# A change to a kernel

A Trainium2 kernel in raw Bass. Each change is traced through the code before it is run; then its result is given, and at the end why.

## The inputs

From the reference program:

~~~python
D_MODEL = 1024
BATCH = 1
SEQ = 1024
DEPTH = 1
DEC_BATCH = 1
DEC_SEQ = 512
PAST_LEN = 128
MIX_WIDTH = D_MODEL
HY_WIDTH = MIX_WIDTH // 2
ML_WIDTH = MIX_WIDTH - HY_WIDTH
ML_HEADS = 4
ML_HEAD_DIM = ML_WIDTH // ML_HEADS
ML_CHUNK = 64
HY_ORDER = 2
HY_EMB = 33
HY_BANDS = (HY_EMB - 1) // 2
HY_FILTER_HIDDEN = 64
HY_DECAY_TARGET = 1e-2
HY_FAST_DECAY_PCT = 0.3
HY_SLOW_DECAY_PCT = 1.5
HY_MAX_DECAY = math.log(HY_DECAY_TARGET) / HY_FAST_DECAY_PCT
HY_MIN_DECAY = math.log(HY_DECAY_TARGET) / HY_SLOW_DECAY_PCT
D_FF = 2816
EPS = 1e-6
OFF_Q = 3 * HY_WIDTH
OFF_K = OFF_Q + ML_WIDTH
OFF_V = OFF_K + ML_WIDTH
OFF_O = OFF_V + ML_WIDTH
OFF_G = OFF_O + ML_WIDTH
N_GATE = 4 * ML_HEADS
P_IN = OFF_G + N_GATE
CONV_CH = OFF_V
kernel_name = "hyena_mlstm_parallel_encoder"
F32 = jnp.float32
_drawn_inputs = setup_inputs
def setup_inputs(seed: int = 0) -> dict:
    key = jax.random.key(seed)
    ks = jax.random.split(key, 28)
    nrm = lambda k, shape, scale: jax.random.normal(k, shape, F32) * scale
    is_f = jnp.array([0.0, 1.0, 0.0, 1.0], F32)[None, :, None]
    gate_b = jnp.where(is_f > 0,
                       3.0 + 3.0 * jax.random.uniform(ks[5], (DEPTH, 4, ML_HEADS), F32),
                       0.1 * jax.random.normal(ks[6], (DEPTH, 4, ML_HEADS), F32)).reshape(DEPTH, N_GATE)
    return {
        "x_prompt": nrm(ks[0], (BATCH, SEQ, D_MODEL), 1.0),
        "x_sample": nrm(ks[1], (DEC_BATCH, DEC_SEQ, D_MODEL), 1.0),
        "norm1_g": 1.0 + nrm(ks[2], (DEPTH, D_MODEL), 0.02),
        "w_in": nrm(ks[3], (DEPTH, D_MODEL, P_IN), D_MODEL ** -0.5),
        "conv_w": nrm(ks[4], (DEPTH, 3, CONV_CH), 3 ** -0.5),
        "conv_b": nrm(ks[7], (DEPTH, CONV_CH), 0.02),
        "gate_b": gate_b,
        "filt_w1": nrm(ks[8], (DEPTH, HY_EMB, HY_FILTER_HIDDEN), HY_EMB ** -0.5),
        "filt_b1": nrm(ks[9], (DEPTH, HY_FILTER_HIDDEN), 0.1),
        "filt_freq1": 1.0 + nrm(ks[10], (DEPTH, HY_FILTER_HIDDEN), 0.1),
        "filt_w2": nrm(ks[11], (DEPTH, HY_FILTER_HIDDEN, HY_FILTER_HIDDEN), HY_FILTER_HIDDEN ** -0.5),
        "filt_b2": nrm(ks[12], (DEPTH, HY_FILTER_HIDDEN), 0.1),
        "filt_freq2": 1.0 + nrm(ks[13], (DEPTH, HY_FILTER_HIDDEN), 0.1),
        "filt_w3": nrm(ks[14], (DEPTH, HY_FILTER_HIDDEN, 2 * HY_ORDER * HY_WIDTH), HY_FILTER_HIDDEN ** -0.5),
        "hy_bias": nrm(ks[15], (DEPTH, HY_ORDER, HY_WIDTH), 0.1),
        "ml_norm_g": 1.0 + nrm(ks[16], (DEPTH, ML_WIDTH), 0.02),
        "w_out": nrm(ks[17], (DEPTH, MIX_WIDTH, D_MODEL), MIX_WIDTH ** -0.5),
        "norm2_g": 1.0 + nrm(ks[18], (DEPTH, D_MODEL), 0.02),
        "w_up": nrm(ks[19], (DEPTH, D_MODEL, 2 * D_FF), D_MODEL ** -0.5),
        "ffn_conv_w": nrm(ks[20], (DEPTH, 3, 2 * D_FF), 3 ** -0.5),
        "ffn_conv_b": nrm(ks[21], (DEPTH, 2 * D_FF), 0.02),
        "w_down": nrm(ks[22], (DEPTH, D_FF, D_MODEL), D_FF ** -0.5),
        "final_g": 1.0 + nrm(ks[23], (D_MODEL,), 0.02),
    }
def setup_inputs(seed=0):
    import zlib
    import numpy as np
    out = dict(_drawn_inputs(seed))
    spreads = {}
    factors = {'ml_norm_g': 8.0, 'norm2_g': 4.641, 'ffn_conv_b': 4.463, 'final_g': 2.894}
    for name, (base, spread) in spreads.items():
        noise = np.random.default_rng([zlib.crc32(name.encode()), seed]).standard_normal(out[name].shape)
        drawn = base * np.exp(spread * noise) if base else spread * noise
        out[name] = __import__('jax').numpy.asarray(drawn.astype(out[name].dtype))
    for name, factor in factors.items():
        out[name] = (out[name] * factor).astype(out[name].dtype)
    return out
~~~

## The kernel

This version passes the check below. Parts that the changes do not touch are left out, as marked.

~~~python
import math
from contextlib import ExitStack
import numpy as np
import concourse.bass as bass
from concourse import mybir
from concourse.alu_op_type import AluOpType as ALU
F32, F32R = mybir.dt.float32, mybir.dt.float32r
ACT = mybir.ActivationFunctionType
P = 128
D = 1024
KD = D // P
SEQS = [(0, 1024), (1024, 512)]
T = sum(n for _, n in SEQS)
TT = T // P
# ... lines 15 to 17 left out
HEADS, HD = 4, 128
# ... lines 19 to 21 left out
KF = FF // P
# ... lines 23 to 46 left out
        run = 1
# ... lines 48 to 63 left out
    def sb(self, name, shape, dt=F32):
        return self.ctx.enter_context(self.nc.sbuf_tensor(f"{self.name}_{name}", shape, dt))
# ... lines 66 to 88 left out
def norm_transpose(block, p, g, ident, ht_hi, ht_lo, bank, junk, x_dram=None, x_sb=None):
# ... lines 90 to 130 left out
    def _(dve):
        dve.memset(eps[:, :], EPS).then_inc(eps_set, 1)
        dve.wait_ge(gain_loaded, 16)
        def scale(k, b, turn, kind, before):
# ... lines 135 to 139 left out
            dve.scalar_tensor_tensor(xn[b][:, :], x_of(k, b), rstd[:, bass.ds(k, 1)], gain[:, :],
                                     ALU.mult, ALU.mult).then_inc(xn_ready, 1)
        def low(k, b, turn, kind, before):
            for h in range(2):
                dve.wait_ge(hi_ready, k * 2 + h + 1)
                dve.tensor_tensor(ht_lo[:, 4 * h:4 * h + 4, bass.ds(k * P, P)], bank[2 * b + h][:, :, :],
                                  ht_hi[:, 4 * h:4 * h + 4, bass.ds(k * P, P)].bitcast(F32),
                                  ALU.subtract).then_inc(lo_ready, 1)
# ... lines 148 to 173 left out
def add_neighbours(dve, u, acc, w_prev, w_next, half_step, done, k):
    for t0, n in SEQS:
        dve.scalar_tensor_tensor(u[:, t0 + 1:t0 + n], acc[:, t0:t0 + n - 1], w_prev, u[:, t0 + 1:t0 + n],
                                 ALU.mult, ALU.add).then_inc(half_step, 1)
    for s, (t0, n) in enumerate(SEQS):
        dve.wait_ge(half_step, k * 2 + s + 1)
        last = dve.scalar_tensor_tensor(u[:, t0:t0 + n - 1], acc[:, t0 + 1:t0 + n], w_next, u[:, t0:t0 + n - 1],
                                        ALU.mult, ALU.add)
    last.then_inc(done, 1)
C1, S1, RH = math.cos(math.pi / 8), math.sin(math.pi / 8), math.sqrt(0.5)
def filter_tables():
    zs, ts = [], []
    for _, n in SEQS:
        t = np.linspace(0.0, 1.0, n, dtype=np.float32)[:, None]
        bands = (EMB - 1) // 2
        freqs = np.linspace(1e-4, bands - 1, bands, dtype=np.float32)
        ang = np.float32(2.0 * math.pi / n) * np.arange(n, dtype=np.float32)[:, None] * freqs[None, :]
        zs.append(np.concatenate([t, np.cos(ang), -np.sin(ang)], axis=-1).astype(np.float32))
        ts.append(-t[:, 0])
    lo, hi = math.log(1e-2) / 1.5, math.log(1e-2) / 0.3
    rates = np.abs(np.linspace(lo, hi, HY, dtype=np.float32))
    return (np.ascontiguousarray(np.concatenate(zs).T), np.ascontiguousarray(np.concatenate(ts).reshape(TT, P).T),
            np.ascontiguousarray(np.broadcast_to(rates, (P, HY))))
class Chain:
    def __init__(self, eng, sem):
        self.eng, self.sem, self.count = eng, sem, 0
# ... lines 200 to 205 left out
HC = HY // 2
DIRS = 2
GATE_P = 64
SUB = 64
def radix(s):
    return SEQS[s][1] // SUB
def spectral_classes(s):
    if radix(s) == 16:
        return [(c4, c4 + 8) if kb == 0 else (7 - c4, 15 - c4) for c4 in range(CLASSES) for kb in range(2)]
    return [(c4, 7 - c4) for c4 in range(CLASSES)]
def reflected(s, tile, u):
    return tile % 2 == 1 if radix(s) == 16 else u == 1
def frequencies(s, c):
    return c + 2 * radix(s) * np.arange(SUB)
def filter_transform_tables(s):
    n = SEQS[s][1]
    b = n // 4
    m = np.arange(b)[:, None]
    per = b // P
    out = np.zeros((CLASSES, P, 3, per, per, P), np.float32)
    for tile, classes in enumerate(spectral_classes(s)):
        ks = [2 * n - 1 - frequencies(s, c) if reflected(s, tile, u) else frequencies(s, c) for u, c in enumerate(classes)]
        phase = 2 * np.pi * ((m * (2 * np.concatenate(ks)[None, :] + 1)) % (4 * n)) / (4 * n)
        for j, a in enumerate((np.cos(phase), np.sin(phase), -np.sin(phase))):
            out[tile // per, :, j, :, tile % per] = a.reshape(per, P, P).transpose(1, 0, 2)
    return out
def split_tables(s):
    n, r = SEQS[s][1], radix(s)
    q, nb = P // r, n // P
    tiles = spectral_classes(s)
    a, c = np.arange(r)[:, None], np.array(tiles).T.reshape(1, -1)
    phi = 2 * np.pi * ((a * (2 * c + 1)) % (4 * r)) / (4 * r)
    w = np.stack([np.cos(phi), -np.sin(phi)], axis=1).reshape(r, 2, 2, len(tiles))
    outer = np.zeros((P, 4, P), np.float32)
    for h in range(2):
# ... lines 241 to 247 stand in the diff
        for u, cls in enumerate(pair):
# ... lines 249 to 257 stand in the diff
TILE_ORDER = [MIX_V_O[:N_CONV - N_QK + N_V] + [N_KINDS - 1] + MIX_V_O[N_CONV - N_QK + N_V:] + list(range(N_QK)),
              [N_KINDS - 1] + MIX_V_O + list(range(N_QK))]
def plan(streams, work, even=False):
    clock, done, order, at = {}, {}, [], [0] * len(streams)
    while True:
        best = None
# ... lines 264 to 275 left out
        start, rank, n, step, engine, time, delay = best
# ... lines 277 to 280 left out
    assert len(order) == sum(len(stream) for stream in streams)
    return order
class Ahead:
    def __init__(self, nc, w):
        big = SEQS[0][1] // P
        with ExitStack() as ctx:
# ... lines 287 to 293 stand in the diff
            with ExitStack() as streams:
                f = Phase(nc, streams, "mix", part_of=w)
                self.split1, self.classes1 = f.sb("split1", [P, big, 2, HC]), f.sb("classes1", [P, 2 * big, HC])
            self.wo_raw = Phase(nc, ctx, "out_raw", part_of=w).sb("w", [P, KD, 2, D // 2])
        with ExitStack() as ctx:
# ... lines 299 to 305 stand in the diff
        self.y_stored = [w.sem(f"y_stored{st}") for st in range(4)]
        self.head_stored = [w.sem(f"head_stored{s}") for s in range(len(SEQS))]
        self.wo_loaded, self.so_loaded = [w.sem(f"wo_loaded{n}") for n in range(KD)], [w.sem(f"so_loaded{b}") for b in range(2)]
        self.last_stored = w.sem("last_stored")
        self.stored, self.store_counts = None, None
def token_rows(tok_d, s, first, width):
    t0, n = SEQS[s]
    return tok_d.rearrange("t p c -> (t p) c")[t0:t0 + n, first:first + width].rearrange("(p b) c -> p b c", b=n // P)
def projections_filters_and_gates(nc, x_dram, g, w_tiles, conv_par, gate_bias, fwd, neg_t, rates, par, ident,
# ... lines 315 to 318 left out
    tiles = [(s, k) for s in range(len(SEQS)) for k in TILE_ORDER[s]]
    jobs = [(o, s, half) for o in range(ORDER) for s in range(len(SEQS)) for half in range(2)]
    taps_before = [sum(nts[s] for _, s, _ in jobs[:c]) for c in range(len(jobs) + 1)]
# ... lines 322 to 329 left out
    gate_tiles = [i for i, (_, k) in enumerate(tiles) if IN_KINDS[k] == "gate"]
    scan_parts = [(d, s) for d in range(DIRS) for s in range(len(SEQS))]
    def kind_of(i):
        return IN_KINDS[tiles[i][1]]
    def first_x(s):
        return SEQS[s][0] // P
    def quads(i):
        return range(nts[tiles[i][0]] // quad)
    def last_product(i):
        return ("product", i, chunks[tiles[i][0]] - 1, pieces - 1)
# ... lines 340 to 342 left out
    def work(step):
        kind, a = step[0], step[1:]
        if kind == "load_x":
            ring = 3 if a[0] < nts[0] else 2
            old = a[0] - ring
# ... lines 348 to 367 left out
        if kind == "product":
            i, c, kq = a
            s = tiles[i][0]
# ... lines 371 to 380 left out
                return "DVE", 0.2 + 1.15 * chunks[tiles[a[0]][0]], 0, [("centre", a[0])]
            return "DVE", 0.1 + 0.6 * chunks[tiles[a[0]][0]], 0, [last_product(a[0])] + ([u_done(a[0] - 2)] if a[0] >= 2 else [])
# ... lines 383 to 510 left out
    turn_at, done_at, before, last_use = {}, {}, {}, None
# ... lines 512 to 526 left out
    with ExitStack() as ctx:
# ... lines 528 to 544 left out
        sem = {x: p.sem(x) for x in (
            "par_loaded const_set gain_loaded gain1_loaded squared_x rooted_x rstd_ready xn_ready turned_x high_x low_x w_high w_low multiplied centred half_step u_ready "
            "turned t_copied activated hid_loaded hid_done hid_step sined h2_loaded h2_high h2_low "
            "f_loaded w3_step w3_high w3_low tapped decay_ready decayed fixed squared added summed rooted biased step staged k_ready k_copied "
            "gates_loaded g_act g_dve soft own_ready past_ready m_ready a_ready top_ready exp_done col_turned col_copied g_stored").split()}
# ... lines 550 to 554 left out
        with ExitStack() as rest:
# ... lines 556 to 577 left out
            with ExitStack() as two:
                f = Phase(nc, two, "filt2", part_of=p)
                kout = [f.sb(f"kout{b}", [P, max(sns), HC]) for b in range(outs)]
                tab = [f.sb(f"tab{b}", [P, 2, max(sns), max(sns), P]) for b in range(2)]
# ... lines 582 to 613 left out
        with nc.Block() as block:
            @block.sync
            def _(sp):
                def load_x(k):
                    buf, loaded, _ = x_of(k)
                    ring = 3 if k < nts[0] else 2
                    if k == nts[0]:
                        sp.dma_start(gain1[:, :], g.rearrange("(a d) -> a d", a=1).broadcast_to([P, D])).then_inc(sem["gain1_loaded"], 16)
                    if k % nts[0] >= ring or (k > nts[0] and k - nts[0] >= ring):
                        sp.wait_ge(sem["xn_ready"], k - ring + 1)
                    sp.dma_start(buf[:, :], x_dram[k, :, :]).then_inc(loaded, 16)
                def load_w(i):
                    if i >= 2:
                        sp.wait_ge(sem["w_low"], i - 1)
                    sp.dma_start(raw[i % 2][:, :, :], w_tiles[tiles[i][1], :, :, :]).then_inc(raw_loaded[i % 2], 16)
# ... lines 629 to 638 left out
                def load_tab(c, ri, cls):
# ... lines 640 to 646 left out
                    sp.dma_start(tab[v % 2][:, :, 0:sns[s], 0:sns[s], :], fwd[s][cls][:, wanted]).then_inc(tab_loaded[v % 2], 16)
                def store_k(c, ri, cls):
# ... lines 649 to 652 left out
                    for u2 in range(2):
                        sp.dma_start(k_d[s][o, cls * s_n:(cls + 1) * s_n, half, ri * SUB:(ri + 1) * SUB, u2, :].rearrange("k j e -> j k e"),
                                     kout[v % outs][u2 * SUB:(u2 + 1) * SUB, 0:s_n, :]).then_inc(k_stored[v % outs], 16)
# ... lines 656 to 671 left out
                def load_ahead(n):
                    if n == 0:
                        sp.wait_ge(sem["multiplied"], n0)
# ... lines 675 to 678 left out
                    elif n <= len(inner_tiles):
                        s, t = inner_tiles[n - 1]
                        sp.dma_start(ahead.tab[s][:, t, :, :, :], inner_tab[s][:, t]).then_inc(ahead.tab_loaded[s], 16)
# ... lines 682 to 689 left out
                    elif n == z_from + 3:
# ... lines 691 to 693 left out
                        for d in range(DIRS):
                            sp.dma_start(ahead.fade[:, d, :, :], fade_d[32 * d:32 * d + HEADS, :].rearrange("(a h) t -> a h t", a=1
                                         ).broadcast_to([P, HEADS, TT])).then_inc(ahead.const_loaded, 16)
# ... lines 697 to 723 left out
            def _(pool):
# ... lines 725 to 739 left out
                def add_squares(c, tt):
# ... lines 741 to 748 left out
                    else:
                        pool.tensor_tensor(power[:, :, :], power[:, :, :], squares[m % 2][:, :, :], ALU.add).then_inc(sem["added"], 1)
# ... lines 751 to 754 left out
            def _(pe):
# ... lines 756 to 771 left out
                def product(i, c, kq):
# ... lines 773 to 789 left out
                    if ("product", i, c, kq) == last_product(i):
                        last.then_inc(sem["multiplied"], 1)
# ... lines 792 to 808 left out
                def tap(c, tt):
# ... lines 810 to 817 left out
                    rows = slice(SEQS[s][0] + tt * P, SEQS[s][0] + (tt + 1) * P)
# ... lines 819 to 821 left out
                    pe.matmul(dst, h2[0:HID, rows], w3_lo[:, :, cols], start=False, stop=True).then_inc(sem["tapped"], 1)
# ... lines 823 to 856 left out
            def _(act):
# ... lines 858 to 870 left out
                def high_w(i):
                    b = i % 2
                    act.wait_ge(raw_loaded[b], 16 * (i // 2 + 1))
                    if i >= 2:
                        act.wait_ge(sem["multiplied"], i - 1)
                    act.activation(w_hi[b][:, :, :], raw[b][:, :, :], ACT.Copy).then_inc(sem["w_high"], 1)
                def centre(i):
# ... lines 878 to 880 left out
                    act.wait_ge(sem["multiplied"], i + 1)
# ... lines 882 to 893 left out
                def finish(i):
# ... lines 895 to 899 left out
                    if i == len(tiles) - 1:
                        act.wait_ge(sem["activated"], done_at[i] + 1)
                        act.dma_start(qk_d[tiles[i][1], :, SEQS[1][0]:T], out[i % 2][:, 0:nt, :].rearrange("p a b -> p (a b)")).then_inc(ahead.last_stored, 16)
# ... lines 903 to 958 left out
            def _(dve):
                ch, hid, gch = Chain(dve, sem["step"]), Chain(dve, sem["hid_step"]), Chain(dve, sem["g_dve"])
                def scale_x(k):
# ... lines 962 to 967 left out
                    dve.scalar_tensor_tensor(xn_of(k)[:, :], buf[:, :], rstd[:, k:k + 1], (gain if k < nts[0] else gain1)[:, :],
                                             ALU.mult, ALU.mult).then_inc(sem["xn_ready"], 1)
                def low_x(k, h):
# ... lines 971 to 973 left out
                    dve.tensor_tensor(lo[:, 4 * h:4 * h + 4, at:at + P], bank_x(k, h),
                                      hi[:, 4 * h:4 * h + 4, at:at + P].bitcast(F32), ALU.subtract).then_inc(sem["low_x"], 1)
                def low_w(i):
                    b = i % 2
                    dve.wait_ge(sem["w_high"], i + 1)
                    dve.tensor_tensor(w_lo[b][:, :, :], raw[b][:, :, :], w_hi[b][:, :, :].bitcast(F32), ALU.subtract).then_inc(sem["w_low"], 1)
                def gather(i):
# ... lines 981 to 983 left out
                    if kind in ("qk", "mix"):
                        at = half_before[i]
                        dve.wait_ge(sem["centred"], at + 1)
                        dve.scalar_tensor_tensor(u[b][:, 1:n], acc[b][:, 0:n - 1], cp[:, k, 0:1], u[b][:, 1:n],
                                                 ALU.mult, ALU.add).then_inc(sem["half_step"], 1)
                        dve.wait_ge(sem["half_step"], at + 1)
                        dve.scalar_tensor_tensor(u[b][:, 0:n - 1], acc[b][:, 1:n], cp[:, k, 2:3], u[b][:, 0:n - 1],
                                                 ALU.mult, ALU.add).then_inc(sem["u_ready"], 1)
                        return
                    dve.wait_ge(sem["multiplied"], i + 1)
# ... lines 994 to 996 left out
                    if kind == "gate":
                        dve.tensor_scalar(u[b][:, 0:n], acc[b][:, 0:n], gb[:, :], None, ALU.add).then_inc(sem["u_ready"], 1)
# ... lines 999 to 1027 left out
                def low_h2():
                    dve.wait_ge(sem["h2_high"], 1)
                    dve.tensor_tensor(h2[HID:P, :], h2_raw[HID:P, :], h2[HID:P, :].bitcast(F32), ALU.subtract).then_inc(sem["h2_low"], 1)
# ... lines 1031 to 1035 left out
                def low_w3(o):
                    dve.wait_ge(sem["w3_high"], o + 1)
                    dve.tensor_tensor(w3_lo[:, :, :].rearrange("p x c -> p (x c)"), flat[0:HID, 1, :],
                                      w3_hi[0:HID, :, :].rearrange("p x c -> p (x c)").bitcast(F32), ALU.subtract).then_inc(sem["w3_low"], 1)
                def decayed_tap(c, tt):
# ... lines 1041 to 1047 left out
                    if tt == 0:
                        last.then_inc(sem["fixed"], 1)
                        dve.wait_ge(sem["fixed"], 2 * c + 1)
                        dve.tensor_tensor(brow[:, :], both[0:1, 0, 0, :], both[0:1, 1, 0, :], ALU.add).then_inc(sem["fixed"], 1)
# ... lines 1052 to 1055 left out
                def add_bias(c):
# ... lines 1057 to 1062 left out
                    dve.tensor_tensor(brow[:, :], root[0:1, :], bias[:, o, half * HC:(half + 1) * HC], ALU.mult).then_inc(sem["biased"], 1)
                    dve.wait_ge(sem["biased"], 2 * c + 1)
                    dve.wait_ge(sem["squared"], taps_before[c + 1])
                    dve.scalar_tensor_tensor(both[0:1, 0, 0, :], brow[:, :], 1.0 / SEQS[s][1], both[0:1, 0, 0, :],
                                             ALU.mult, ALU.add).then_inc(sem["biased"], 1)
# ... lines 1068 to 1108 left out
                def copy_k(c, ri, cls):
# ... lines 1110 to 1114 left out
                    dve.tensor_tensor(kout[v % outs][:, 0:s_n, :], cbank[:, 1 + v % 2, 0:s_n * HC].rearrange("p (k c) -> p k c", k=s_n),
                                      scale_row[c % 2][:, :, :].broadcast_to([P, s_n, HC]), ALU.mult).then_inc(sem["k_copied"], 1)
# ... lines 1117 to 1121 left out
                def scan(n, dst, first, second, op0, op1):
# ... lines 1123 to 1125 left out
                    rows, cols = slice(32 * d, 32 * d + 32), slice(SEQS[s][0], SEQS[s][0] + SEQS[s][1])
# ... lines 1127 to 1137 left out
                def maximum():
                    gch.need(gch.count)
                    dve.tensor_tensor(f_sum[:, :], f_sum[:, :], top[:, :], ALU.add).then_inc(sem["m_ready"], 1)
                    dve.wait_ge(sem["m_ready"], 1)
                    dve.tensor_scalar(gi[:, :], gi[:, :], math.log(HD ** -0.5), None, ALU.add).then_inc(sem["a_ready"], 1)
                    dve.tensor_scalar(top[:, :], top[:, :], -1.0, None, ALU.mult).then_inc(sem["top_ready"], 1)
# ... lines 1144 to 1153 left out
                def past_weights():
                    low = tiled(top)
                    for rows, cols, back in scans():
                        c0, c1, edge = cols.start // P, cols.stop // P, 0 if back else P - 1
                        to, of = (slice(c0, c1 - 1), slice(c0 + 1, c1)) if back else (slice(c0 + 1, c1), slice(c0, c1 - 1))
# ... lines 1159 to 1166 left out
def long_convolutions_and_heads(nc, k_d, qk_d, tok_d, o_d, neg_max_d, ident, y_d, ahead, w_out):
# ... lines 1168 to 1174 left out
    lag, ring = 2, 3
# ... lines 1176 to 1253 left out
    for j in range(len(jobs)):
# ... lines 1255 to 1259 left out
        size = nt / 8
# ... lines 1261 to 1280 left out
    before = {}
    def take(bank, key, release):
        before[bank, key] = uses[bank][-1] if uses[bank] else None
        uses[bank].append(release)
    for step in schedule:
        kind, args = step[0], step[1:]
        if kind == "split":
            v_at[args] = len(v_at)
            before[args] = vy[-2] if len(vy) >= 2 else None
            vy.append(("v_copied", len(v_at)))
# ... lines 1291 to 1304 left out
        elif kind == "attend":
            n = tiles_before[args[0]] + args[1]
            take("a", step, ("combined", DIRS * n + 1))
            take("c", step, ("combined", DIRS * n + 2))
# ... lines 1309 to 1311 left out
    aged_at = {x: n for n, x in enumerate((j, i, d) for j in range(len(jobs)) for i in range(nts[jobs[j][1]]) for d in range(DIRS)
                                          if carried(d, jobs[j][1], outwards(jobs[j][1])[i]))}
    with ExitStack() as ctx:
        p = Phase(nc, ctx, "mix")
        big = max(nts)
        p.sb("ahead", [P, ahead.size])
        z_slot, otab, tab, mask, gm, fade = ahead.z, ahead.otab, ahead.tab, ahead.mask, ahead.gm, ahead.fade
        a_cols, floor_cols, own_cols, past_cols = ahead.cols
        p.sb("sample", [P, 4 * big * HC])
        split_slot, class_slot = [None, ahead.split1], [None, ahead.classes1]
        kf = [p.sb(f"kf{b}", [P, 2, HC]) for b in range(ring)]
        og = p.sb("og", [P, T])
        gate_slot = [p.sb("gate0", [P, big, HC]), p.sb("gate1", [P, big // 2, HC])]
        class_slot[0] = p.sb("classes0", [P, 2 * big, HC])
        split_slot[0] = p.sb("split0", [P, big, 2, HC])
        def slot(st):
            return (0, 0) if st < 2 else (1, (st - 2) * big // 2)
        def z(st):
            i, b0 = slot(st)
            return z_slot[i][:, b0:b0 + len(blocks(st)), :]
        def split(st):
            i, b0 = slot(st)
            return split_slot[i][:, b0:b0 + len(blocks(st)), :, :]
        def classes(st):
# ... lines 1336 to 1341 stand in the diff
        keys = [p.sb(f"keys{d}", [P, big, HD]) for d in range(DIRS)]
        state = p.sb("state", [P, big, DIRS, W])
        den, rden = p.sb("den", [P, big, DIRS]), p.sb("rden", [P, big, DIRS])
        ss, rs = p.sb("ss", [P, big]), p.sb("rs", [P, big])
        eps = p.sb("eps", [P, 1])
        xacc = [p.ps(f"xacc{b}", [P, 2, HC]) for b in range(2)]
# ... lines 1348 to 1354 stand in the diff
        sem = {x: p.sem(x) for x in names}
        z_loaded, y_stored, tab_loaded, head_stored = ahead.z_loaded, ahead.y_stored, ahead.tab_loaded, ahead.head_stored
        to_classes, to_split = ([p.sem(f"{x}{st}") for st in range(len(streams))] for x in ("to_classes", "to_split"))
        k_loaded = [p.sem(f"k_loaded{b}") for b in range(ring)]
        gate_loaded = [p.sem(f"gate_loaded{b}") for b in range(2)]
        head_loaded, og_loaded = ([p.sem(f"{x}{s}") for s in range(len(SEQS))] for x in ("head_loaded", "og_loaded"))
# ... lines 1361 to 1370 left out
        with nc.Block() as block:
            @block.sync
            def _(sp):
                def load_k(g):
                    o, st, t = pairs[g]
                    s, half = streams[st]
                    sp.dma_start(kf[g % ring][:, :, :], k_d[s][o, t, half, :, :, :]).then_inc(k_loaded[g % ring], 16)
# ... lines 1378 to 1389 left out
                def shuffle_classes(o, st, b):
                    sp.wait_ge(sem["v_copied"], v_at[o, st, b] + 1)
# ... lines 1392 to 1394 left out
                                 split(st)[:, b, :, :].rearrange("p h e -> p (h e)")).then_inc(to_classes[st], 16)
                def shuffle_split(o, st):
                    sp.wait_ge(sem["g_copied"], last_pair[o, st] + 1)
                    for b in blocks(st):
                        sp.dma_start(split(st)[:, b, :, :].rearrange("p h e -> p (h e)"),
                                     classes(st)[b::len(blocks(st)), :, :].rearrange("w (t h) e -> w t (h e)", h=2)
# ... lines 1401 to 1407 stand in the diff
                        i, n = gate_of(o, st)
                        same = [x for x in turns if slot(x[1])[0] == i]
                        if n + 1 < len(same):
                            load_gate(*same[n + 1])
                def load_head(j):
                    h, s = jobs[j]
                    t0, n = SEQS[s]
                    first = t0 // P
                    if h:
                        sp.wait_ge(sem["attended"], DIRS * tiles_before[j - 1])
                    for d in range(DIRS):
                        sp.dma_start(e[d][:, first:first + nts[s], :].rearrange("p t q -> p (t q)"),
                                     neg_max_d[32 * d + h:32 * d + h + 1, t0:t0 + n].broadcast_to([P, n])).then_inc(head_loaded[s], 16)
                    sp.dma_start(k[:, t0:t0 + n], qk_d[HEADS + h, :, t0:t0 + n]).then_inc(head_loaded[s], 16)
# ... lines 1422 to 1440 left out
                def load_first_outputs():
                    sp.wait_ge(head_stored[1], 16 * HEADS)
# ... lines 1443 to 1457 left out
                for step in schedule:
                    kind, args = step[0], step[1:]
                    if kind == "split":
                        shuffle_classes(*args)
                        if args == (0, 0, nts[0] - 1):
                            for g in range(ring):
# ... lines 1464 to 1487 left out
            @block.gpsimd
            def _(pool):
# ... lines 1490 to 1492 left out
                def add_mask(j):
# ... lines 1494 to 1496 left out
                    for d in range(DIRS):
                        part = e[d][:, first:first + nts[s], :]
                        pool.tensor_tensor(part, part, mask[:, d:d + 1, :].broadcast_to([P, nts[s], P]),
                                           ALU.add).then_inc(sem["diag_ready"], 1)
# ... lines 1501 to 1505 left out
            @block.tensor
            def _(pe):
# ... lines 1508 to 1510 left out
                def split_tile(o, st, b):
# ... lines 1512 to 1520 left out
                    last.then_inc(sem["v_ready"], 1)
                def forward(g):
                    o, st, t = pairs[g]
                    s, _ = streams[st]
                    if t == 0:
# ... lines 1526 to 1532 stand in the diff
                def inverse(g):
                    o, st, t = pairs[g]
                    s, _ = streams[st]
                    pe.wait_ge(sem["multiplied"], g + 1)
# ... lines 1537 to 1545 stand in the diff
                    out = vyacc[vy_of["join", o, st, b]]
                    if b == 0:
                        pe.wait_ge(to_split[st], 16 * nts[s] * (o + 1))
                    free(before["join", (o, st, b)])
                    for h in range(2):
                        last = pe.matmul(out[:, 0, :], otab[s][:, 2 + h, :], split(st)[:, b, h, :], start=h == 0, stop=h == 1)
# ... lines 1552 to 1607 left out
            @block.scalar
            def _(act):
                def copy_split(o, st, b):
                    act.wait_ge(sem["v_ready"], v_at[o, st, b] + 1)
                    act.activation(split(st)[:, b, :, :], vyacc[vy_of["split", o, st, b]][:, :, :], ACT.Copy).then_inc(sem["v_copied"], 1)
                def copy_classes(g):
                    o, st, t = pairs[g]
                    act.wait_ge(sem["g_ready"], g + 1)
                    act.activation(classes(st)[:, 2 * t:2 * t + 2, :], gacc[:, :, :], ACT.Copy).then_inc(sem["g_copied"], 1)
# ... lines 1617 to 1631 left out
                def weigh_tile(j, tt):
# ... lines 1633 to 1637 left out
                    if tt == 0:
                        act.wait_ge(sem["diag_ready"], DIRS * (j + 1))
                    for d in range(DIRS):
                        last = act.activation(e[d][:, tile, :], e[d][:, tile, :], ACT.Exp, bias=a_cols[:, tile, d, h:h + 1])
                    last.then_inc(sem["exp_ready"], 1)
                def scale_keys(j, i):
# ... lines 1644 to 1648 left out
                    for x in range(quad):
                        for d in range(DIRS):
# ... lines 1651 to 1653 left out
                def age(j, i):
                    h, s = jobs[j]
                    first, tt = SEQS[s][0] // P, outwards(s)[i]
                    for d, name in ((0, "a"), (1, "c")):
                        if carried(d, s, tt):
                            act.wait_ge(sem["attended"], DIRS * (tiles_before[j] + i) + d + 1)
                            act.activation(state[:, tt, d, :], bank[name][:, 0:W], ACT.Copy,
                                           scale=past_cols[:, first + tt, d, h:h + 1]).then_inc(sem["aged"], 1)
                def magnitude(j):
                    nt = nts[jobs[j][1]]
                    act.wait_ge(sem["combined"], DIRS * tiles_before[j + 1])
# ... lines 1665 to 1668 left out
                    act.activation(rs[:, 0:nt], ss[:, 0:nt], ACT.Sqrt, bias=eps[:, :], scale=1.0 / HD).then_inc(sem["rooted_head"], 1)
                run({"split": copy_split, "inverse": copy_classes, "turn": copy_turned, "store": store_turned,
                     "weigh": weigh_tile, "keys": scale_keys, "attend": age, "magnitude": magnitude, "root": root})
            @block.vector
            def _(dve):
                ch = Chain(dve, sem["norm_step"])
# ... lines 1675 to 1687 stand in the diff
                        dve.wait_ge(gate_loaded[i], 16 * (n + 1))
                    dve.wait_ge(sem["y_ready"], y_at[o, st, b] + 1)
                    dve.tensor_tensor(z(st)[:, b, :], vyacc[vy_of["join", o, st, b]][:, 0, :], gate_slot[i][:, b, :],
                                      ALU.mult).then_inc(sem["z_ready"], 1)
                def weigh(j, i):
# ... lines 1693 to 1699 left out
                    for d in range(DIRS):
                        part = e[d][:, tile:tile + quad, :].rearrange("p t q -> p (t q)")
                        last = dve.tensor_tensor(part, bank["b"][:, :], part, ALU.mult)
                    last.then_inc(sem["weighted"], 1)
                def add_state(j, i):
# ... lines 1705 to 1712 left out
                    for d, c, to in ((0, i, i + 1), (1, nt - 1 - i, nt - 2 - i)):
                        part = bank["bc"[i % 2]][:, d * W:(d + 1) * W]
                        if i == 0:
                            last = dve.tensor_copy(state[:, to, d, :], part)
                        else:
                            last = dve.scalar_tensor_tensor(state[:, to, d, :], state[:, c, d, :],
                                                            fade[:, d, h, first + c:first + c + 1], part, ALU.mult, ALU.add)
                    last.then_inc(sem["stated"], 1)
                def combine(j, i):
# ... lines 1722 to 1724 left out
                    for d, name in ((0, "a"), (1, "c")):
                        dve.wait_ge(sem["attended"], DIRS * n + d + 1)
                        own = bank[name][:, W:2 * W]
                        if carried(d, s, tt):
                            dve.wait_ge(sem["aged"], aged_at[j, i, d] + 1)
                            last = dve.tensor_tensor(state[:, tt, d, :], own, state[:, tt, d, :], ALU.add)
# ... lines 1731 to 1741 left out
                def weight(j, d):
                    nt = nts[jobs[j][1]]
                    if d == 0:
                        dve.wait_ge(sem["combined"], DIRS * tiles_before[j + 1])
                        ch.need(ch.count)
                    ch(dve.tensor_tensor(part_of(j, d), part_of(j, d), rden[:, 0:nt, d:d + 1].broadcast_to([P, nt, HD]), ALU.mult))
                def add(j):
                    ch.need(ch.count)
                    ch(dve.tensor_tensor(part_of(j, 0), part_of(j, 0), part_of(j, 1), ALU.add))
                def square(j):
                    ch.need(ch.count)
                    ch(dve.tensor_tensor(part_of(j, 1), part_of(j, 0), part_of(j, 0), ALU.mult))
# ... lines 1754 to 1757 left out
                def unit(j):
# ... lines 1759 to 1761 left out
                    dve.tensor_tensor(part_of(j, 0), part_of(j, 0), rs[:, 0:nt].unsqueeze(2).broadcast_to([P, nt, HD]),
                                      ALU.mult).then_inc(sem["normed"], 1)
                def scale(j, i):
# ... lines 1765 to 1770 left out
                    dve.scalar_tensor_tensor(og[:, cs], bank["b"][:, :], gm[:, h:h + 1], og[:, cs],
                                             ALU.mult, ALU.mult).then_inc(sem["scaled"], 1)
                run({"forward": multiply, "join": finish, "keys": weigh, "link": add_state, "attend": combine, "shares": shares,
                     "weight": weight, "add": add, "square": square, "reduce": reduce, "unit": unit, "turn_head": scale})
def output_and_mlp(nc, ahead, y_d, x_dram, g, w_tiles, conv_par, ident, g_d, w_halves, x_d, final_g, outs):
    pairs, half, per_part = KF // 2, D // 2, 8
    parts, ring = -(-KF // per_part), 4
# ... lines 1778 to 1901 left out
    with ExitStack() as ctx:
# ... lines 1903 to 1907 left out
        sem = {x: p.sem(x) for x in names}
        raw_loaded, d_loaded = [p.sem(f"raw_loaded{b}") for b in range(2)], [p.sem(f"d_loaded{b}") for b in range(ring)]
# ... lines 1910 to 1919 left out
        with ExitStack() as normed:
# ... lines 1921 to 1939 left out
            with ExitStack() as up:
# ... lines 1941 to 1944 left out
                sg, prod = f.sb("silu_gate", [P, T]), f.sb("prod", [P, T])
# ... lines 1946 to 1969 left out
        with nc.Block() as block:
            @block.sync
            def _(sp):
# ... lines 1973 to 1993 left out
                def load_d(h, k):
                    n = h * pairs + k
                    if n >= ring:
                        sp.wait_ge(sem["d_low"], n - ring + 1)
                    else:
                        out_left()
                    sp.dma_start(d_raw[n % ring][:, :, :], w_halves[h, k, :, :, :]).then_inc(d_loaded[n % ring], 16)
# ... lines 2001 to 2010 left out
                def load_x(h, t):
                    b, n = t % 2, turn(h, t)
                    if (h, t) == (0, 0):
                        sp.wait_ge(sem["multiplied"], n_tiles)
                        sp.dma_start(y_gain[:, :], final_g.rearrange("(a d) -> a d", a=1).broadcast_to([P, D])).then_inc(sem["final_loaded"], 16)
                    elif (h, t) == (0, 1):
                        sp.wait_ge(sem["multiplied"], n_tiles)
# ... lines 2018 to 2024 left out
                sp.wait_ge(ahead.head_stored[0], 16 * HEADS)
# ... lines 2026 to 2034 left out
            def _(pool):
                def store(k):
                    pool.wait_ge(sem["gated"], k + 1)
                    pool.dma_start(g_d[k, :, :], prod[:, :]).then_inc(stored, 16)
# ... lines 2039 to 2047 left out
            def _(act):
# ... lines 2049 to 2071 left out
                def high_w(i):
                    act.wait_ge(raw_loaded[i % 2], 16 * (i // 2 + 1))
                    if i >= 2:
                        act.wait_ge(sem["multiplied"], i - 1)
                    act.activation(w_hi[i % 2][:, :, :], raw[i % 2][:, :, :], ACT.Copy).then_inc(sem["w_high"], 1)
                def centre(i):
                    if i == 0:
                        act.wait_ge(sem["par_loaded"], 16)
                    act.wait_ge(sem["multiplied"], i + 1)
# ... lines 2081 to 2088 left out
                def high_d(h, k):
                    n = h * pairs + k
                    act.wait_ge(d_loaded[n % ring], 16 * (n // ring + 1))
# ... lines 2092 to 2097 left out
                    elif k:
                        act.wait_ge(sem["multiplied"], n_tiles)
                    act.activation(d_hi[k][:, :, :], d_raw[n % ring][:, :, :], ACT.Copy).then_inc(sem["d_high"], 1)
                def high_s(h, t, part):
# ... lines 2102 to 2105 left out
                    elif t:
                        act.wait_ge(sem["multiplied"], n_tiles)
# ... lines 2108 to 2123 left out
            def _(dve):
                def low_wo(h, k):
                    n, ks = h * (KD // 2) + k, slice(2 * k, 2 * k + 2)
                    dve.wait_ge(sem["o_high"], n + 1)
                    dve.tensor_tensor(wo_lo[:, ks, :], wo_raw[:, n, :, :], wo_hi[:, ks, :].bitcast(F32), ALU.subtract).then_inc(sem["o_low"], 1)
                def low_so(h, t):
                    n = h * TT + t
                    dve.wait_ge(sem["t_high"], n + 1)
                    dve.tensor_tensor(so_lo[n % 2][:, :, :], raw_of(n)[:, :, :], so_hi[n % 2][:, :, :].bitcast(F32), ALU.subtract).then_inc(sem["t_low"], 1)
                def add_o(h, t):
# ... lines 2134 to 2138 left out
                    dve.tensor_tensor(x, dacc[n % 2][:, :], x, ALU.add).then_inc(sem["added_o"], 1)
                def scale_x(k):
# ... lines 2141 to 2146 left out
                    dve.scalar_tensor_tensor(row(k), row(k), rstd[:, k:k + 1], gain[:, :], ALU.mult, ALU.mult).then_inc(sem["xn_ready"], 1)
                def low_x(k, h):
                    cs = columns_of(k)
                    dve.wait_ge(sem["high_x"], 2 * k + h + 1)
                    dve.tensor_tensor(ht_lo[:, 4 * h:4 * h + 4, cs], turn_bank(h),
                                      ht_hi[:, 4 * h:4 * h + 4, cs].bitcast(F32), ALU.subtract).then_inc(sem["low_x"], 1)
                def low_w(i):
                    dve.wait_ge(sem["w_high"], i + 1)
                    dve.tensor_tensor(w_lo[i % 2][:, :, :], raw[i % 2][:, :, :], w_hi[i % 2][:, :, :].bitcast(F32), ALU.subtract).then_inc(sem["w_low"], 1)
# ... lines 2156 to 2160 left out
                def gate(k):
# ... lines 2162 to 2164 left out
                    dve.tensor_tensor(prod[:, :], sg[:, :], u[0][:, :], ALU.mult).then_inc(sem["gated"], 1)
                def low_d(h, k):
                    n = h * pairs + k
                    dve.wait_ge(sem["d_high"], n + 1)
                    dve.tensor_tensor(d_lo[k][:, :, :], d_raw[n % ring][:, :, :], d_hi[k][:, :, :].bitcast(F32), ALU.subtract).then_inc(sem["d_low"], 1)
                def low_s(h, t, part):
# ... lines 2171 to 2173 left out
                    dve.tensor_tensor(s_lo[b][:, ks, :], s_raw[b][:, 0:len(kts), :], s_hi[b][:, ks, :].bitcast(F32), ALU.subtract).then_inc(s_low[b], 1)
                def add(h, t):
# ... lines 2176 to 2181 left out
                    dve.tensor_tensor(dst, dacc[b][:, :], x_row[b][:, :], ALU.add).then_inc(added[b], 1)
                def total(t):
                    dve.wait_ge(sem["squared0"], t + 1)
                    dve.wait_ge(sem["squared1"], t + 1)
                    dve.tensor_tensor(sums[:, 1, t:t + 1], sums[:, 1, t:t + 1], sums[:, 0, t:t + 1], ALU.add).then_inc(sem["totalled"], 1)
                def scale(t):
# ... lines 2188 to 2195 left out
                    dve.scalar_tensor_tensor(y[t % 2][:, half:D], y_second[t % 2][:, :], y_rstd[:, t:t + 1], y_gain[:, half:D],
                                             ALU.mult, ALU.mult).then_inc(sem["y_ready"], 1)
# ... lines 2198 to 2201 left out
            def _(pe):
# ... lines 2203 to 2221 left out
                def product(i, c, kq):
# ... lines 2223 to 2235 left out
                    if (c, kq) == (NCH - 1, pieces - 1):
                        last.then_inc(sem["multiplied"], 1)
# ... lines 2238 to 2257 left out
def encoder(nc, a, out_prompt, out_sample):
# ... lines 2259 to 2271 left out
    with ExitStack() as whole:
# ... lines 2273 to 2282 left out
        fwd, outer, inner = ([a[f"{x}{s}"] for s in range(len(SEQS))] for x in ("fwd", "outer", "inner"))
# ... lines 2284 to 2340 left out
~~~

## The check

Each version is built for the chip and then run in the instruction-level simulator with its race detector on. The run must end, and the outputs must be finite and agree with the reference within bounds. A version can fail by a data race, a semaphore race, a deadlock, NaN or inf, wrong values, a read of memory that it has not written, or a refusal by the build. The simulator fills memory that was never written with NaN and refuses most reads of bytes that still belong to an earlier tile.

## Change 1, to the kernel above

~~~diff
--- before.py
+++ after.py
@@ -241,7 +241,7 @@
         for i in range(q):
             outer[i::q, h, i * r:(i + 1) * r] = w[:, :, h].reshape(r, r)
         outer[:, 2 + h] = outer[:, h].T
-    inner = np.zeros((P, len(tiles), 2, 3, P), np.float32)
+    inner = np.zeros((P, len(tiles), 2, 2, P), np.float32)
     m = np.arange(SUB)[:, None]
     rows = (np.arange(SUB).reshape(q, 1, nb) + SUB * np.arange(2)[:, None]).reshape(-1)
     for t, pair in enumerate(tiles):
@@ -249,9 +249,8 @@
             psi = 2 * np.pi * ((m * (2 * frequencies(s, cls)[None, :] + 1)) % (4 * n)) / (4 * n)
             co, si = np.cos(psi), np.sin(psi)
             sign = 1.0 if reflected(s, t, u) else -1.0
-            inner[:, t, u, 0] = np.block([[co, -si], [si, co]])[rows]
-            inner[:, t, u, 1] = np.block([[co.T, si.T], [-sign * co.T, -sign * si.T]])[:, rows]
-            inner[:, t, u, 2] = np.block([[-sign * si.T, sign * co.T], [-si.T, co.T]])[:, rows]
+            inner[:, t, u, 0] = np.block([[co, sign * si], [si, -sign * co]])[rows]
+            inner[:, t, u, 1] = np.block([[co.T, si.T], [sign * si.T, -sign * co.T]])[:, rows]
     return outer, inner
 N_KINDS = len(IN_KINDS)
 MIX_V_O = list(range(FIRST_MIX, FIRST_O + N_O))
@@ -287,7 +286,7 @@
             f = Phase(nc, ctx, "mix", part_of=w)
             self.z = [f.sb(f"z{b}", [P, big, HC]) for b in range(2)]
             self.otab = [f.sb(f"otab{s}", [P, 4, P]) for s in range(len(SEQS))]
-            self.tab = [f.sb(f"tab{s}", [P, len(spectral_classes(s)), 2, 3, P]) for s in range(len(SEQS))]
+            self.tab = [f.sb(f"tab{s}", [P, len(spectral_classes(s)), 2, 2, P]) for s in range(len(SEQS))]
             self.cols = [f.sb(x, [P, TT, DIRS, HEADS]) for x in ("a_cols", "floor_cols", "own_cols", "past_cols")]
             self.fade = f.sb("fade", [P, DIRS, HEADS, TT])
             self.mask, self.gm = f.sb("mask", [P, DIRS, P]), f.sb("gain", [P, HEADS])
@@ -299,7 +298,7 @@
             f = Phase(nc, ctx, "out_first", part_of=w)
             f.sb("skipped", [P, big, HC])
             self.so_raw = [f.sb(f"s_raw{b}", [P, KD, P]) for b in range(2)]
-        self.size = 2 * big * HC + 2 * 4 * P + sum(len(spectral_classes(s)) for s in range(len(SEQS))) * 6 * P + 5 * TT * DIRS * HEADS + DIRS * P + HEADS
+        self.size = 2 * big * HC + 2 * 4 * P + sum(len(spectral_classes(s)) for s in range(len(SEQS))) * 4 * P + 5 * TT * DIRS * HEADS + DIRS * P + HEADS
         self.otab_loaded, self.const_loaded = w.sem("otab_loaded"), w.sem("const_loaded")
         self.z_loaded = [w.sem(f"z_loaded{st}") for st in range(4)]
         self.tab_loaded = [w.sem(f"tab_loaded{s}") for s in range(len(SEQS))]
@@ -1336,6 +1335,7 @@
             i, b0 = slot(st)
             return class_slot[i][:, 2 * b0:2 * (b0 + len(blocks(st))), :]
         prod = [p.sb(f"prod{b}", [P, 2, 2, HC]) for b in range(2)]
+        whole = [p.sb(f"whole{b}", [P, 2, HC]) for b in range(2)]
         q, k = (p.sb(x, [P, T]) for x in ("q", "k"))
         v = p.sb("v", [P, TT, W])
         e = [p.sb(f"e{d}", [P, TT, P]) for d in range(DIRS)]
@@ -1348,7 +1348,7 @@
         gacc = p.ps("gacc", [P, 2, HC])
         vyacc = [p.ps(f"vyacc{b}", [P, 2, HC]) for b in range(2)]
         bank = {x: p.ps(f"bank_{x}", [P, CH]) for x in "abc"}
-        names = ("v_ready v_copied x_ready multiplied g_ready g_copied "
+        names = ("v_ready v_copied x_ready crossed multiplied g_ready g_copied "
                  "y_ready z_ready transposed copied "
                  "const_set diag_ready scored k_turned k_copied exp_ready weighted linked stated attended aged combined "
                  "abs_ready norm_step squared rooted_head normed turned scaled").split()
@@ -1401,7 +1401,7 @@
                                      ).then_inc(to_split[st], 16)
                 def load_after(g):
                     if g + ring < len(pairs):
-                        sp.wait_ge(sem["multiplied"], g + 1)
+                        sp.wait_ge(sem["crossed"], 3 * (g + 1))
                         load_k(g + ring)
                 def gate_after(o, st, b):
                     if b == len(blocks(st)) - 1:
@@ -1526,7 +1526,7 @@
                         pe.wait_ge(tab_loaded[s], 16 * n_tiles[s])
                         pe.wait_ge(to_classes[st], 16 * nts[s] * (o + 1))
                     if g >= 2:
-                        pe.wait_ge(sem["multiplied"], g - 1)
+                        pe.wait_ge(sem["crossed"], 3 * (g - 1))
                     for u in range(2):
                         last = pe.matmul(xacc[g % 2][:, u, :], tab[s][:, t, u, 0, :], classes(st)[:, 2 * t + u, :], start=True, stop=True)
                     last.then_inc(sem["x_ready"], 1)
@@ -1537,9 +1537,7 @@
                     if g:
                         pe.wait_ge(sem["g_copied"], g)
                     for u in range(2):
-                        for i in range(2):
-                            last = pe.matmul(gacc[:, u, :], tab[s][:, t, u, 1 + i, :], prod[g % 2][:, u, i, :],
-                                             start=i == 0, stop=i == 1)
+                        last = pe.matmul(gacc[:, u, :], tab[s][:, t, u, 1, :], whole[g % 2][:, u, :], start=True, stop=True)
                     last.then_inc(sem["g_ready"], 1)
                 def join_tile(o, st, b):
                     s, _ = streams[st]
@@ -1675,13 +1673,16 @@
                 def multiply(g):
                     dve.wait_ge(k_loaded[g % ring], 16 * (g // ring + 1))
                     dve.wait_ge(sem["x_ready"], g + 1)
+                    x, kk, pr, to = xacc[g % 2], kf[g % ring], prod[g % 2], whole[g % 2]
+                    dve.tensor_tensor(pr[0:SUB, :, 1, :], x[0:SUB, :, :], kk[SUB:P, :, :], ALU.mult).then_inc(sem["crossed"], 1)
+                    dve.tensor_tensor(pr[SUB:P, :, 1, :], x[SUB:P, :, :], kk[0:SUB, :, :], ALU.mult).then_inc(sem["crossed"], 1)
+                    dve.tensor_tensor(pr[:, :, 0, :], x[:, :, :], kk[:, :, :], ALU.mult).then_inc(sem["crossed"], 1)
                     if g >= 2:
                         dve.wait_ge(sem["g_ready"], g - 1)
-                    x, kk = xacc[g % 2], kf[g % ring]
-                    dve.tensor_tensor(prod[g % 2][:, :, 0, :], x[:, :, :], kk[:, :, :], ALU.mult)
-                    dve.tensor_tensor(prod[g % 2][0:SUB, :, 1, :], x[0:SUB, :, :], kk[SUB:P, :, :], ALU.mult)
-                    dve.tensor_tensor(prod[g % 2][SUB:P, :, 1, :], x[SUB:P, :, :], kk[0:SUB, :, :],
-                                      ALU.mult).then_inc(sem["multiplied"], 1)
+                    dve.wait_ge(sem["crossed"], 3 * g + 2)
+                    dve.tensor_tensor(to[SUB:P, :, :], pr[SUB:P, :, 1, :], pr[0:SUB, :, 1, :], ALU.subtract)
+                    dve.wait_ge(sem["crossed"], 3 * g + 3)
+                    dve.tensor_tensor(to[0:SUB, :, :], pr[0:SUB, :, 0, :], pr[SUB:P, :, 0, :], ALU.add).then_inc(sem["multiplied"], 1)
                 def finish(o, st, b):
                     i, n = gate_of(o, st)
                     if b == 0:
~~~

### Trace

1. The diff, hunk by hunk.
- `split_tables`: `inner` shrinks from 3 to 2 matrices per `(t, u)`; matrix 0 gets a new right block column, and one inverse matrix replaces two.
- `Ahead`: `tab` follows that shape; `self.size` counts `4 * P` per tile instead of `6 * P`.
- New SBUF tensors `whole0`, `whole1`, each `[P, 2, HC]`.
- New semaphore `crossed`.
- `load_after`: the reload of `kf[g % ring]` waits on `crossed >= 3 * (g + 1)`.
- `forward`: the rewrite of PSUM `xacc[g % 2]` waits on `crossed >= 3 * (g - 1)`.
- `inverse`: one matmul per `u` into `gacc`, reading `tab[s][:, t, u, 1, :]` and `whole[g % 2]`.
- `multiply`: three products into `prod`, each incrementing `crossed`; then a subtract and an add from halves of `prod` into halves of `whole`; the add increments `multiplied`.

2. Legality of the two new combining instructions. With `SUB = 64` and `P = 128`:
- `dve.tensor_tensor(to[SUB:P, :, :], pr[SUB:P, :, 1, :], pr[0:SUB, :, 1, :], ALU.subtract)` has inputs that start at partitions 64 and 0.
- `dve.tensor_tensor(to[0:SUB, :, :], pr[0:SUB, :, 0, :], pr[SUB:P, :, 0, :], ALU.add)` has inputs that start at partitions 0 and 64.

Are both inputs in SBUF? `prod = [p.sb(f"prod{b}", [P, 2, 2, HC]) ...]`, and `sb` calls `self.nc.sbuf_tensor`, so they are. The Trainium skill, "VectorE: DVE Perf Modes", states that the compiler back end compares the start partitions of the SBUF inputs of `tensor_tensor` and refuses the instruction with NCC_IBIR297 when they differ.

Why do the three products escape that rule? In `x[0:SUB, :, :], kk[SUB:P, :, :]`, `x` is `xacc[g % 2]`, made by `p.ps`, so it lies in PSUM and only `kk` is an SBUF input; there is no second SBUF start partition to compare. The new pair reads `prod` twice, and both instructions meet the refusal condition for every `g`, from `g = 0` on. The check builds for the chip before it simulates.

3. The same two instructions on the engine, if the build let them through. The same skill text defines an instruction with two SBUF inputs starting in different quadrants as the first half of a hang: it needs a later Vector instruction that is not held and whose second read shares a quadrant. The subtract has its second input on quadrants 0 and 1, the add on quadrants 2 and 3, which share none. The add's output starts in quadrant 0 after an output that started in quadrant 2, so by the stated model it is held until the subtract finishes. What follows the add on DVE comes from `schedule`, whose lines are left out. This question stays behind step 2.

4. Counts of `crossed`. `multiply(g)` adds 3, so after the products of pair `g` the value is `3 * (g + 1)`.
- `g = 0`: products give 1, 2, 3; the subtract waits for 2, the add for 3.
- `g = 1`: 4, 5, 6; waits 5 and 6.
- `g = 10`: 31, 32, 33; waits 32 and 33.
- The last pair `G - 1`, with `G = len(pairs)`: waits `3G - 1` and `3G`, both reached by its own products.

The subtract reads `pr[.., 1, :]` in both halves, written by products one and two, and `3 * g + 2` counts them. Could another increment meet that wait? Only DVE increments `crossed`, and the Trainium skill, "PSUM — Partial Sum Buffer", gives the VectorE queue as strict FIFO with updates fired on completion. The waits `3 * g + 3` need all three products, since `multiply(g + 1)` stands behind that wait in the stream. No cycle forms: every wait is on instructions issued earlier.

5. Reuse of `kf` and `xacc`. Both are read only by the three products. `load_after(0)` waits for 3 and reloads `kf[0]` with pair 3; `load_after(4)` waits for 15 and reloads `kf[1]` with pair 7. `forward(2)` waits for `3 * 1 = 3`, the products of pair 0 on `xacc[0]`; `forward(5)` waits for 12, the end of pair 3 on `xacc[1]`. Each overwrite follows its last reader.

6. `whole`, first write and reuse. The subtract writes partitions 64 to 127 and the add 0 to 63, for both `u`, so `whole[g % 2][:, u, :]` is fully written. `inverse(g)` waits `multiplied >= g + 1`. The subtract carries no increment; only the add does, so the upper half is ordered against the matmul solely through the add finishing after the subtract, which FIFO order and the hold of step 3 support. A race detector that demands a semaphore here would be a possible later finding, not a certain one. For the rewrite, `dve.wait_ge(sem["g_ready"], g - 1)` stands before the subtract: at `g = 2` it waits for `inverse(0)`, the reader of `whole[0]`.

7. Reuse of `prod`. The `g_ready` wait moved below the products, which is sound for TensorE, as it no longer reads `prod`. The readers are now the subtract and add of pair `g - 2`. Between them and the products of pair `g` lies `multiply(g - 1)`, with waits on `crossed` for products issued after those readers. The order holds through those waits, since the products they count stand behind the readers in the same in-order queue.

8. Values. Write `Xr`, `Xi` for the old forward halves and `A`, `B` for the halves of `kk`. The old inverse used `co.T` on `Xr*A - sign*Xi*B` and `-si.T` on `sign*Xr*B + Xi*A`. The old right column `[-si; co]` times `-sign` is `[sign*si; -sign*co]`, so the new lower half is `X' = -sign*Xi`.
- Add: `Xr*A + X'*B = Xr*A - sign*Xi*B`, met by the row `[co.T, si.T]`, as before.
- Subtract: `X'*A - Xr*B = -sign*Xi*A - Xr*B`. Times the row `[sign*si.T, -sign*co.T]` this gives `-(Xi*A + sign*Xr*B)` on `si.T` and `+(Xi*A + sign*Xr*B)` on `co.T`, equal to the old sum of `[-sign*si.T, sign*co.T]` and `[-si.T, co.T]` terms.

The algebra agrees for both signs.

9. Sizes and PSUM. `spectral_classes` gives 8 and 4 tiles if `CLASSES` is 4, whose definition is left out; `tab` holds `2 * 2 * P` words per tile, equal to the new `4 * P` in `self.size`. The declaration of the `inner` inputs is left out. `whole` adds `2 * 2 * HC` words against `2 * P` saved per tile; the total cannot be formed. In `gacc` each matmul has `start=True, stop=True` on its own columns and nothing accumulates, so clearing the bank's bits leaves the data of `u = 0` intact.

10. Weighing. The semaphore counts, buffer reuse and algebra close. The unmarked subtract of step 6 and the quadrant hang of step 3 are possible faults that need a run. The subtract and add of step 2, each with two SBUF inputs starting at partitions 0 and 64, meet a stated refusal rule on every schedule and before any simulation. The forecast is that the build refuses the kernel.

Verdict before the run: the build refuses it (chance of passing: 7 in 100).

### Result

The version failed with a data race.

~~~text
RaceCondition: Serialization hazard (Vector (DVE) instruction with SBUF inputs in different quadrants then Vector (DVE) read through the second SBUF read interface): the earlier instruction is DVE instruction #702 and engine DVE is only synchronized with DVE instructions through #700 when the current instruction issues; the earlier instruction's two SBUF tensor inputs start in different quadrants (groups of 32 partitions), the current one has two SBUF tensor inputs or may run in a two-port perf mode (trn2: and reads a quadrant of the earlier one's second input), and the engine does not wait until it is empty before any instruction after the earlier one, the current one included: it can hang.
Earlier instruction:
I-9068 : DVE TensorTensor wait:S[mix_crossed]>=12 out=[dt.float32@mix_whole1_set:[[512, 64], [1, 512]]] in=[dt.float32@mix_prod1_set:[[1024, 64], [512, 2], [1, 256]], dt.float32@mix_prod1_set+65536:[[1024, 64], [512, 2], [1, 256]]] op=AluOpType.add  update:S[mix_multiplied]++1
Current instruction:
I-9070 : DVE TensorTensor wait:S[mix_abs_ready]>=1 out=[dt.float32@mix_den_set:[[16, 128], [1, 8]]] in=[dt.float32@mix_den_set:[[16, 128], [1, 8]], dt.float32@mix_floor_cols_set+64:[[96, 128], [4, 8]]] op=AluOpType.max  update:S[mix_norm_step]++1
~~~

## Trying a fix

Step 3 named this hang rule but left the add's follower open. The message supplies it: #702, waiting for `crossed` >= 12, is the add of `g = 3`, since `3 * g + 3 = 12`. Its inputs start at partitions 0 and 64 of `prod1`, and the second covers quadrants 2 and 3. The current max on `den` has two SBUF inputs over 128 partitions, so it shares them. DVE has observed completion only through #700, likely the third product; the wait on `abs_ready` adds no knowledge of #702. The change's two-SBUF-input add set this off. DVE must see the add complete before this max. The end of `multiply` covers every follower, whatever `schedule` picks, including the max whose lines are left out. The subtract needs no own wait: the add's output quadrant holds it, and their second inputs share no quadrant.

~~~diff
--- before.py
+++ after.py
@@ -1684,4 +1684,5 @@
                     dve.wait_ge(sem["crossed"], 3 * g + 3)
                     dve.tensor_tensor(to[0:SUB, :, :], pr[0:SUB, :, 0, :], pr[SUB:P, :, 0, :], ALU.add).then_inc(sem["multiplied"], 1)
+                    dve.wait_ge(sem["multiplied"], g + 1)
                 def finish(o, st, b):
                     i, n = gate_of(o, st)
~~~

After the add of pair `g`, `multiplied` is `g + 1`, so the new wait is met by the instruction before it and cannot close a cycle. Every later DVE instruction then follows the completed add and the subtract before it. No space is added. The remaining risk is a fault that the first one hid, such as a wrong value or the subtract being judged by itself; the trace's algebra and the hold speak against both. Chance of passing: 88 in 100.

The patched version passed the check.

The run confirms that the wait closes the reported hazard under the simulator's rules, and that no second fault was hidden; the patched version was not run on a chip. The patch keeps the whole change and cures the fault, but DVE now also waits before an unheld follower that shares no quadrant or has no second SBUF read, and needs no wait for this hazard. A held follower would have waited anyway. A wait ahead of each exposed follower, such as the max, is another place to mend.

## Why change 1 failed

The Trainium skill, "VectorE: DVE Perf Modes", supplies the rule: an instruction with two SBUF inputs in different quadrants stays exposed until a wait on it, an explicit drain or a held instruction. Before the change `x` lay in PSUM, so no product had two SBUF inputs. By the skill's model a trn2 chip can hang (not run). The page says the compiler back end refuses such operands; the patched version, which keeps them, passed, so this check's build did not apply that refusal.

The trace in hindsight. Step 2 read the skill's NCC_IBIR297 rule as certain for this check: "both instructions meet the refusal condition for every `g`". That this build applies the comparison was assumed, and step 10 ranked it first. The run reached the simulator.

Step 3 named the real hazard and tested only the subtract against the add (correctly: no shared quadrant, add held). It then dropped the question: "This question stays behind step 2." The add was never tested as the earlier instruction. The max and the schedule are left out, but the printed `weight`, `add`, `square` and `unit` run on the same engine with two inputs that are not both in PSUM by the code's own use, and in SBUF if `part_of`, whose definition is left out, names SBUF tensors. A follower of that kind is unheld if it stands directly after the add with all operands starting at partition 0, and exposed if nothing waits on the add.

The counts of steps 4 and 5 and the algebra of step 8 recount correctly. The unmarked subtract of step 6 remains in the patched version, which passed. The `prod` reuse of step 7 now also stands behind the new wait.

To carry over. When a change adds a VectorE instruction whose two SBUF inputs start in different quadrants, test the held and hang conditions against every VectorE instruction that the schedule may place after it, including those of unrelated streams, up to the first wait on it, explicit drain or held instruction. Do not count on a build refusal to come first.
